# A change to a kernel

A Trainium2 kernel in Tile. Each change is traced through the code before it is run; then its result is given, and at the end why.

## The inputs

From the reference program:

~~~python
D_MODEL = 1024
BATCH = 1
SEQ = 256
DEPTH = 1
CHUNK = 64
CONV_DIM = D_MODEL
CONV_WIDTH = 31
GLA_HEADS = 4
GLA_DK = D_MODEL // 2
GLA_DV = D_MODEL
GLA_HK = GLA_DK // GLA_HEADS
GLA_HV = GLA_DV // GLA_HEADS
GATE_RANK = 16
GATE_TAU = 16.0
N_GROUPS = 8
EXPERTS_PER_GROUP = 8
N_EXPERTS = N_GROUPS * EXPERTS_PER_GROUP
TOP_K = 2
D_EXPERT = D_MODEL // 2
MOE_BLOCK = 128
LN_EPS = 1e-5
RMS_EPS = 1e-6
DEEPNORM_ALPHA = (2.0 * DEPTH) ** 0.25
DEEPNORM_BETA = (8.0 * DEPTH) ** -0.25
IN_SPLITS = (CONV_DIM, CONV_DIM, GLA_DK, GLA_DK, GLA_DV, GLA_DV, GATE_RANK, D_MODEL, D_MODEL)
D_IN_PROJ = sum(IN_SPLITS)
PLE_DIM = 256
EPS = 1e-6
LRU_WIDTH = 1024
LRU_BLOCKS = 8
LRU_BLOCK = LRU_WIDTH // LRU_BLOCKS
LRU_CONV = 4
LRU_C = 8.0
N_HEADS = 8
HEAD_DIM = 128
N_KV_HEADS = 2
GROUP = N_HEADS // N_KV_HEADS
ATTN_WIDTH = N_HEADS * HEAD_DIM
KV_WIDTH = N_KV_HEADS * HEAD_DIM
IDX_HEADS = 8
IDX_DIM = 64
TOPK_MAX = 256
Q_BLOCK = 128
N_BUCKETS = 32
MAX_DISTANCE = 128
D_FF = 3072
def setup_inputs(seed=0):
    out = dict(first_inputs(seed))
    for name, value in second_inputs(seed + 1).items():
        if name != "x":
            out[name + "_2"] = value
    return out
def setup_inputs(seed=0):
    import zlib
    import numpy as np
    out = dict(_drawn_inputs(seed))
    spreads = {}
    factors = {'b_in': 3.885,
     'conv_b': 3.681,
     'conv_ln_g': 2.86,
     'conv_ln_b': 5.34,
     'b_conv_out': 4.132,
     'b_gate_up': 3.554,
     'gla_norm_g': 3.708,
     'b_router_group': 6.873,
     'b_router_expert': 7.423,
     'lru_conv_b_2': 4.165,
     'lru_ba_2': 64.0,
     'lru_bx_2': 43.147,
     'q_norm_2': 8.0,
     'k_norm_2': 8.0,
     'ffn_conv_b_2': 8.0,
     'ple_norm_2': 7.568}
    for name, (base, spread) in spreads.items():
        noise = np.random.default_rng([zlib.crc32(name.encode()), seed]).standard_normal(out[name].shape)
        drawn = base * np.exp(spread * noise) if base else spread * noise
        out[name] = __import__('jax').numpy.asarray(drawn.astype(out[name].dtype))
    for name, factor in factors.items():
        out[name] = (out[name] * factor).astype(out[name].dtype)
    return out
~~~

## The kernel

This version passes the check below. Parts that the changes do not touch are left out, as marked.

~~~python
import math
from contextlib import ExitStack
import numpy as np
import concourse.bass as bass
import concourse.tile as tile
from concourse import mybir
F32 = mybir.dt.float32
F32R = mybir.dt.float32r
I32 = mybir.dt.int32
U32 = mybir.dt.uint32
AF = mybir.ActivationFunctionType
ALU = mybir.AluOpType
AX = mybir.AxisListType
PSUM = bass.MemoryType.PSUM
T = 256
D = 1024
P = 128
KC = D // P
NT = T // P
ALPHA = 2.0 ** 0.25
# ... lines 21 to 23 left out
N_EXP = 64
CAP = 32
N_BLK = 15
N_RING = (4, 1, 5)
# ... lines 28 to 40 left out
VEC = {}
ROW = {}
CON = {}
# ... lines 44 to 49 left out
NVEC = _pack(VEC, [
# ... lines 51 to 53 left out
    ("q_norm", 1), ("k_norm", 1), ("fconv_w", 72), ("fconv_b", 24), ("ln1_b", 8), ("ln1_g", 8), ("mix_norm", 8),
])
NROW = _pack(ROW, [
    ("b_k", 512), ("b_v", 1024), ("b_out", 1024),
    ("ln1_g", 1024), ("ln1_b", 1024), ("ln2_g", 1024), ("ln2_b", 1024),
    ("ffn_norm", 1024), ("ple_norm", 1024), ("b_rt", 72),
])
NCON = _pack(CON, [("ident", 128), ("sl", 128), ("su", 128), ("cind", 2), ("iota", 64), ("causal", 128), ("buck", 384)])
# ... lines 62 to 66 left out
def consts():
# ... lines 68 to 72 left out
    put("ident", np.eye(P))
# ... lines 74 to 85 left out
def layout(inp):
# ... lines 87 to 89 left out
    out["x"] = np.ascontiguousarray(x.reshape(NT, P, D).transpose(1, 0, 2)).reshape(P, NT * D)
    out["xT"] = np.ascontiguousarray(x.T.reshape(KC, P, T).transpose(1, 0, 2)).reshape(P, KC * T)
# ... lines 92 to 104 left out
    out["wsm"] = np.ascontiguousarray(wf.reshape(KC, P, -1).transpose(1, 0, 2)).reshape(P, -1)
# ... lines 106 to 111 left out
    wm = np.empty((N_EXP, 6, P, 2, 1024), np.float32)
    wm[:, 0:4, :, :, 0:512] = g["w1"][0].reshape(N_EXP, 4, 2, P, 512).transpose(0, 1, 3, 2, 4)
    wm[:, 0:4, :, :, 512:1024] = g["w3"][0].reshape(N_EXP, 4, 2, P, 512).transpose(0, 1, 3, 2, 4)
    wm[:, 4:6] = g["w2"][0].reshape(N_EXP, 4, P, 2, 512).transpose(0, 3, 2, 1, 4).reshape(N_EXP, 2, P, 2, 1024)
    out["wm"] = wm.reshape(N_EXP, 6, P, 2048)
# ... lines 117 to 127 left out
    out["wsm2"] = np.ascontiguousarray(w.reshape(KC, P, -1).transpose(1, 0, 2)).reshape(P, -1)
# ... lines 129 to 131 left out
    wp = g["w_ple_proj_2"][0].reshape(2, P, 2, 512).transpose(2, 1, 0, 3).reshape(2, P, D)
    out["wpp"] = np.ascontiguousarray(np.concatenate([wp, np.stack([pT, pT])], 2))
    out["rel"] = np.ascontiguousarray(g["rel_bias_2"])
    vec = {
# ... lines 136 to 141 left out
        "fconv_w": g["ffn_conv_w_2"][0], "fconv_b": g["ffn_conv_b_2"][0], "ln1_b": g["ln1_b"][0], "ln1_g": g["ln1_g"][0], "mix_norm": g["mix_norm_2"][0],
    }
    out["vec"] = np.ascontiguousarray(np.concatenate([_pcol(vec[n]) for n in VEC], 1))
    row = {
        "b_k": b1("k"), "b_v": b1("v"), "b_out": g["b_out"][0],
        "ln1_g": g["ln1_g"][0], "ln1_b": g["ln1_b"][0],
        "ln2_g": g["ln2_g"][0], "ln2_b": g["ln2_b"][0],
        "ffn_norm": g["ffn_norm_2"][0], "ple_norm": g["ple_norm_2"][0],
        "b_rt": np.concatenate([g["b_router_group"][0], g["b_router_expert"][0]]),
# ... lines 151 to 156 left out
class Builder:
    def __init__(self, tc, I, ctx):
        self.tc, self.nc, self.I = tc, tc.nc, I
# ... lines 160 to 162 left out
        self.after, self.ready, self.held = None, [], []
# ... lines 164 to 166 left out
        self.ring = pool(name="ring", bufs=N_RING[0])
        self.small = pool(name="small", bufs=2)
        self.psum = pool(name="psum", bufs=8, space=PSUM)
# ... lines 170 to 173 left out
        self.x1 = self.cpool.tile([P, NT, D], F32, tag="x1", name="x1")
        self.pa, self.pb = pool(name="pa", bufs=1), pool(name="pb", bufs=1)
        self.gain = self.cpool.tile([P, D], F32, tag="gain", name="gain")
    def nm(self, s):
        self.n += 1
        return f"{s}_{self.n}"
    def t(self, pool, shape, tag, dt=F32, bufs=None):
        kw = {} if bufs is None else {"bufs": bufs}
        return pool.tile(shape, dt, tag=tag, name=self.nm(tag), **kw)
    def ps(self):
        return self.t(self.psum, [P, 512], "ps")
    def v(self, name, i=0, n=1):
        o, _ = VEC[name]
        return self.vec[:, o + i:o + i + n]
    def c(self, name):
        o, n = CON[name]
        return self.con[:, o:o + n]
# ... lines 191 to 195 left out
    def spread_row(self, t, name):
        nc = self.nc
        o, w = ROW[name]
        nc.scalar.dma_start(t[0:1, :], self.I["row"][0:1, o:o + w])
        def part(c):
            ps = self.ps()
            nc.tensor.matmul(ps, self.ones[0:1, :], t[0:1, c:c + 512], start=True, stop=True)
            nc.scalar.copy(t[:, c:c + 512], ps)
        return [lambda c=c: part(c) for c in range(0, w, 512)]
    def load_gain(self, name):
        o, w = ROW[name]
        self.nc.sync.dma_start(self.gain, self.I["row"][0:1, o:o + w].to_broadcast([P, w]))
    def load(self, src, pool=None):
        w = self.t(pool or self.ring, [P, 2048], "w")
        self.nc.sync.dma_start(w, src)
        return w
    def next_w(self):
        self.wi += 1
        if self.ready:
            return self.ready.pop(0)
        return self.load(self.W[self.wi - 1])
    def pump(self, n=None):
        if n is None:
            while self.fg or self.bg:
                (self.fg or self.bg).pop(0)()
            return
        if self.fg:
            self.fg.pop(0)()
        for _ in range(min(n, len(self.bg))):
            self.bg.pop(0)()
    def split(self, src, shape, pool, tag="hl"):
# ... lines 227 to 230 left out
        late = lambda i: self.tc.issue_after(self.after[i].ins) if self.after is not None else ExitStack()
        for i in range(n):
            ks = slice(i * shape[1] // n, (i + 1) * shape[1] // n)
            with late(0):
                nc.scalar.copy(hi[:, ks], src[:, ks])
            with late(1):
                nc.vector.tensor_tensor(lo[:, ks], src[:, ks], hi[:, ks].bitcast(F32), ALU.subtract)
        self.pump(self.npump)
        return hi, lo
    def weights(self, k):
        v = lambda a: a.rearrange("p (k c) -> p k c", k=k)
        if self.held:
            hi, lo = self.held.pop(0)
            self.pump(self.npump)
            return v(hi), v(lo)
        return self.split(v(self.next_w()), [P, k, 2048 // k], self.hl)
# ... lines 247 to 254 left out
    def proj_T(self, n, xh, xl, evac, j0=0):
        nc = self.nc
        for j in range(j0, j0 + n):
            whole = self.wi in self.whole
            if not whole:
                hi, lo = self.weights(8)
# ... lines 261 to 282 left out
    def proj_tok(self, nk, xh, xl, evac, ahead=False):
        nc = self.nc
        pss = [self.ps() for _ in range(NT)]
        for kg in range(nk):
            hi, lo = self.weights(4)
# ... lines 288 to 302 left out
    def rpow(self, out, src, scale, eps):
        n = out.shape[-1]
        t = self.t(self.small, [P, n], "rp")
        self.nc.vector.tensor_scalar(t, src, scale, eps, ALU.mult, ALU.add)
# ... lines 307 to 323 left out
    def setup(self):
        nc, I = self.nc, self.I
# ... lines 326 to 328 left out
        self.xt = self.t(self.ring, [P, KC, T], "w")
        w = self.t(self.ring, [P, 2048], "w")
        for h in range(2):
            hs = slice(4 * h, 4 * h + 4)
            nc.sync.dma_start(self.xt[:, hs, :], I["xT"].rearrange("p (k t) -> p k t", k=KC)[:, hs, :])
            nc.sync.dma_start(w[:, h * 1024:(h + 1) * 1024], I["w1"][0][:, h * 1024:(h + 1) * 1024])
        self.ready += [w, self.load(I["w1"][1])]
        self.wsm = self.t(cp, [P, KC, 88], "wsm")
        self.rel = self.t(cp, [32, 8], "rel")
        nc.sync.dma_start(self.wsm, I["wsm"].rearrange("p (k c) -> p k c", k=KC))
# ... lines 339 to 341 left out
        o, n = ROW["b_rt"]
        self.b_rt = self.t(cp, [P, n], "b_rt")
        nc.sync.dma_start(self.b_rt[0:1, :], I["row"][0:1, o:o + n])
    def block1(self):
        nc, I, tc = self.nc, self.I, self.tc
        self.W, self.wi = I["w1"], 0
        ident = self.c("ident")
        with ExitStack() as es:
# ... lines 350 to 353 left out
            s = self.s1 = self.moe_ctx.enter_context(tc.tile_pool(name="s1", bufs=5))
            self.g8 = self.moe_ctx.enter_context(tc.tile_pool(name="g8", bufs=4))
# ... lines 356 to 359 left out
            def q4(shape):
                if not rest:
                    w = self.t(self.g8, [P, 2, 1024], "w")
                    rest.extend([w[:, 0, :], w[:, 1, :]])
                return rest.pop(0).rearrange("p (a b) -> p a b", a=shape[1])
# ... lines 365 to 367 left out
            xh, xl = s8([P, KC, T], F32R), s8([P, KC, T], F32R)
# ... lines 369 to 384 left out
            def dec0():
                ps = self.ps()
                for k in range(KC):
                    r = 32 * (k % 4)
                    nc.tensor.matmul(ps[r:r + 16, :T], self.wsm[:, k, 0:16], xtv[:, k, :], start=(k < 4), stop=(k >= 4),
                                     tile_position=(0, r), skip_group_check=True)
# ... lines 391 to 417 left out
            acc = self.t(self.pa, [P, 8, T], "w")
            cw = VEC["conv_w"][0]
            def tap(m, j):
                wj = self.vec[:, cw + m * CW + j:cw + m * CW + j + 1]
                d = CW - 1 - j
                a = acc[:, m, d:]
# ... lines 424 to 427 left out
            pa = {}
            def ev_g(j, o):
                sg = e2([P, 2, T])
                for i in range(2):
                    m = 2 * j + i
                    nc.scalar.activation(sg[:, i, :], o[:, i, :], AF.Sigmoid, bias=self.v("b_g", m))
                    nc.vector.scalar_tensor_tensor(u[:, m, :], pa[j][:, i, :], self.v("b_a", m), sg[:, i, :], ALU.add, ALU.mult)
                self.bg += [lambda m=m, k=k: tap(m, k) for k in reversed(range(CW)) for m in (2 * j, 2 * j + 1)]
            for i in range(4):
                self.proj_T(1, xh, xl, pa.__setitem__, i)
# ... lines 438 to 457 left out
            vt = self.x1
# ... lines 459 to 464 left out
            def state(t, hp):
                if hp == 0:
                    states.extend([q4([P, 4, 256]) for _ in range(2)])
                pss = [self.ps() for _ in range(2)]
# ... lines 469 to 500 left out
            def outT(t, hp):
# ... lines 502 to 506 left out
                for i in range(4):
                    nc.tensor.transpose(ps[:, i * P:(i + 1) * P], og[:, i * P:(i + 1) * P], ident)
                fs, ts = slice(4 * hp, 4 * hp + 4), slice(t * P, (t + 1) * P)
                y = e2([P, 4, P])
                nc.vector.tensor_tensor(y, ps.rearrange("p (i t) -> p i t", i=4), rT[:, fs, ts], ALU.mult)
                self.split_psum(oh[:, fs, ts], ol[:, fs, ts], y)
            st = lambda t, hp: (lambda: state(t, hp))
            ot = lambda t: [lambda: outT(t, 0), lambda: outT(t, 1)]
            self.fg += [st(0, 0), st(0, 1), nop, lambda: outs(0), st(1, 0), *ot(0), st(1, 1), nop, lambda: outs(1), nop, *ot(1)]
            def gate(b0):
                sg = [q4([P, 4, T]) for _ in range(2)]
                def ev(j, o):
                    for k in range(2):
                        b = b0 + 2 * j + k
                        nc.scalar.activation(sg[j // 2][:, 2 * (j % 2) + k, :], o[:, k, :], AF.Tanh, bias=hb[:, b:b + 1], scale=0.5)
                self.proj_T(4, xh, xl, ev)
                return sg
            self.early = [self.load(I["wm"][0, 0], s), self.load(I["wm"][0, 1], self.pb)]
            sgb = gate(8)
            sga = gate(0)
            while self.fg:
                self.fg.pop(0)()
            self.pump()
            zs = []
            self.conv_norm(acc, s8, q4, g4, zs)
            def ev_go(j, o):
                sv = sgb[j // 2][:, 2 * (j % 2):2 * (j % 2) + 2, :]
                nc.vector.scalar_tensor_tensor(sv, sv, 1.0, o, ALU.add, ALU.mult)
            self.proj_T(4, oh, ol, ev_go)
            self.pump()
            zh, zl = zs
            self.early += [self.load(I["wm"][0, 2 + j], p) for j, p in enumerate((s, s, self.g8))]
            mh, ml = self.t(late, [P, 8, T], "m", F32R), self.t(late, [P, 8, T], "m", F32R)
            def ev_c(j, o):
                sv = sga[j // 2][:, 2 * (j % 2):2 * (j % 2) + 2, :]
                js = slice(2 * j, 2 * j + 2)
                yc = e2([P, 2, T])
                for k in range(2):
                    nc.scalar.activation(yc[:, k, :], o[:, k, :], AF.Identity, bias=self.v("b_co", 2 * j + k))
                nc.vector.scalar_tensor_tensor(sv, sv, 1.0, yc, ALU.add, ALU.mult)
                nc.vector.tensor_tensor(sv, sv, sgb[j // 2][:, 2 * (j % 2):2 * (j % 2) + 2, :], ALU.add)
                nc.scalar.copy(mh[:, js, :], sv)
                nc.vector.tensor_tensor(ml[:, js, :], sv, mh[:, js, :].bitcast(F32), ALU.subtract)
            self.proj_T(4, zh, zl, ev_c)
            self.early.append(self.load(I["wm"][0, 5], self.pa))
            front.close()
            self.ring2 = self.moe_ctx.enter_context(tc.tile_pool(name="ring2", bufs=N_RING[1]))
            x1 = self.x1
            nc.sync.dma_start(x1, I["x"].rearrange("p (t d) -> p t d", t=NT))
# ... lines 556 to 561 stand in the diff
                xc = x1[:, t, c * 512:(c + 1) * 512]
                nc.vector.scalar_tensor_tensor(xc, o, 0.5, xc, ALU.mult, ALU.add)
                self.ln_stats(st, t, c, xc)
            def rbias0():
                ps = self.ps()
                for k in range(KC):
                    nc.tensor.matmul(ps[0:1, :72], self.v("ln1_b", k), self.wsm[:, k, 16:88], start=(k == 0), stop=False)
                nc.tensor.matmul(ps[0:1, :72], self.ones[0:1, 0:1], self.b_rt[0:1, :], start=False, stop=True)
                nc.scalar.copy(self.b_rt[0:1, :], ps[0:1, :72])
            def rbias1():
                ps = self.ps()
                nc.tensor.matmul(ps[:, :72], self.ones[0:1, :], self.b_rt[0:1, :], start=True, stop=True)
                nc.scalar.copy(self.b_rt, ps[:, :72])
            def rscale():
                wr = self.wsm[:, :, 16:88]
                nc.vector.tensor_tensor(wr, wr, self.v("ln1_g", 0, 8).rearrange("p (k o) -> p k o", o=1).to_broadcast([P, KC, 72]), ALU.mult)
            def rcenter():
                ps = self.ps()
                for k in range(KC):
                    nc.tensor.matmul(ps[:, :72], self.ones, self.wsm[:, k, 16:88], start=(k == 0), stop=(k == KC - 1))
                wr = self.wsm[:, :, 16:88]
                nc.vector.scalar_tensor_tensor(wr, ps[:, :72].rearrange("p (o n) -> p o n", o=1).to_broadcast([P, KC, 72]), -1.0 / D, wr,
                                               ALU.mult, ALU.add)
            pl = []
            def xT(c, t):
                ps = self.ps()
                ts = slice(t * P, (t + 1) * P)
                for i in range(4):
                    f = 4 * c + i
                    nc.tensor.transpose(ps[:, i * P:(i + 1) * P], x1[:, t, f * P:(f + 1) * P], ident)
                nc.scalar.copy(x1T[:, 4 * c:4 * c + 4, ts], ps.rearrange("p (i t) -> p i t", i=4))
            def logits(c, t):
# ... lines 594 to 600 stand in the diff
            self.pump()
            rs = [self.t(self.small, [P, 1], "rs1", bufs=2) for _ in range(NT)]
            nb = [self.t(self.small, [P, 1], "nb1", bufs=2) for _ in range(NT)]
            for t in range(NT):
                xT(1, t)
                mv = self.t(self.small, [P, 2], "bmv")
                nc.vector.bn_aggr(mv, st[:, t].rearrange("p a b -> p (a b)"))
# ... lines 608 to 614 stand in the diff
    def conv_norm(self, acc, s8, q4, g4, zs):
        nc = self.nc
        bc = lambda v: v.rearrange("p (o t) -> p o t", o=1).to_broadcast([P, 4, T])
        mean, diag = self.t(g4, [P, T], "mean"), self.t(g4, [P, NT, P], "diag")
        red = [self.t(g4, [P, T], "e", bufs=2) for _ in range(2)]
        over = lambda a: a.rearrange("p m t -> p t m")
        pv, rstd = [], []
        def n1():
            nc.vector.tensor_reduce(red[0], over(acc), AX.X, ALU.add)
        def n1b():
            ps = self.ps()
            nc.tensor.matmul(ps[:, :T], self.ones, red[0], start=True, stop=True)
            nc.scalar.mul(mean, ps[:, :T], 1.0 / D)
            pv.extend([self.ps(), self.ps()])
        def n2(h):
            hs = slice(4 * h, 4 * h + 4)
            nc.vector.tensor_tensor(acc[:, hs, :], acc[:, hs, :], bc(mean), ALU.subtract)
            sq = q4([P, 4, T])
            nc.scalar.activation(sq, acc[:, hs, :], AF.Square)
            nc.vector.tensor_reduce(red[h], over(sq), AX.X, ALU.add)
        def n3():
            for t in range(NT):
                for h in range(2):
                    nc.tensor.matmul(pv[t][:, 0:1], red[h][:, t * P:(t + 1) * P], self.ones[:, 0:1], start=(h == 0), stop=(h == 1))
            for t in range(NT):
                rs = self.t(self.small, [P, 1], "crs")
                self.rpow(rs, pv[t][:, 0:1], 1.0 / D, LN_EPS)
                nc.vector.tensor_scalar(diag[:, t, :], self.c("ident"), rs, None, ALU.mult)
        def n3b():
            ps = self.ps()
            nc.tensor.matmul(ps[:, :T], self.ones, diag.rearrange("p t c -> p (t c)"), start=True, stop=True)
            rstd.append(ps[:, :T])
            zs.extend([s8([P, 8, T], F32R), s8([P, 8, T], F32R)])
        def n4(h):
            zh, zl = zs
            hs = slice(4 * h, 4 * h + 4)
            nc.vector.tensor_tensor(acc[:, hs, :], acc[:, hs, :], bc(rstd[0]), ALU.mult)
            for m in range(4 * h, 4 * h + 4):
                nc.scalar.activation(acc[:, m, :], acc[:, m, :], AF.Silu, bias=self.v("cln_b", m), scale=self.v("cln_g", m))
            nc.scalar.copy(zh[:, hs, :], acc[:, hs, :])
# ... lines 655 to 666 stand in the diff
            room[0] += n
            a = q[:, room[0] - n:room[0]]
            for i, d in enumerate(shape[:1:-1]):
                a = a.rearrange("p (x y) -> p x y", y=d) if i == 0 else a.rearrange("p (x z) y -> p x z y", z=d)
            return a
        pl, rs = self.ln1
        lg = sm([P, NT, 72])
        m8 = sm([P, NT, 8])
# ... lines 675 to 681 stand in the diff
        gl = lg[:, :, 0:8]
        gm, oh, im = sm([P, NT]), sm(B8), sm([P, NT])
        nc.vector.tensor_reduce(gm, gl, AX.X, ALU.max)
        nc.vector.tensor_tensor(oh, gl, last(gm), ALU.is_equal)
        nc.vector.scalar_tensor_tensor(oh, oh, -100.0, io8, ALU.mult, ALU.add)
        nc.vector.tensor_reduce(im, oh, AX.X, ALU.min)
        nc.vector.tensor_tensor(oh, oh, last(im), ALU.is_equal)
        tmp = sm([P, NT, 8, 8])
        for t in range(NT):
            nc.vector.tensor_tensor(tmp[:, t], lg[:, t, 8:72].rearrange("p (g e) -> p e g", g=8),
                                    oh[:, t, :].rearrange("p (o g) -> p o g", o=1).to_broadcast([P, 8, 8]), ALU.mult)
        el, ee, v8 = sm(B8), sm(B8), sm(B8)
        nc.vector.tensor_reduce(el, tmp, AX.X, ALU.add)
        for t in range(NT):
            nc.vector.max(v8[:, t, :], el[:, t, :])
        nc.vector.tensor_copy(m8[:, :, 0:2], v8[:, :, 0:2])
        for t in range(NT):
            nc.vector.match_replace(ee[:, t, :], m8[:, t, :], el[:, t, :], -3.3e38)
        nc.vector.tensor_scalar(ee, ee, -3.3e38, None, ALU.is_equal)
        def spread(out, e, t):
            nc.vector.tensor_tensor(out.rearrange("p (g e) -> p g e", g=8),
                                    oh[:, t, :].rearrange("p (g o) -> p g o", o=1).to_broadcast([P, 8, 8]),
                                    e[:, t, :].rearrange("p (o e) -> p o e", o=1).to_broadcast([P, 8, 8]), ALU.mult)
        for t in range(NT):
            spread(ind[:, t, :], ee, t)
        ps = self.ps()
        nc.tensor.matmul(ps[:, 0:128], sel[:, 0, :], ind.rearrange("p t e -> p (t e)"), start=True, stop=False)
        nc.tensor.matmul(ps[:, 64:128], sel[:, 1, :], ind[:, 0, :], start=False, stop=True)
        nc.vector.scalar_tensor_tensor(self.rk, ps[:, 0:128].rearrange("p (t e) -> p t e", t=NT), 1.0, ind.bitcast(F32), ALU.add, ALU.mult)
        pc = self.ps()
        for t in range(NT):
            nc.tensor.matmul(pc[:, :64], sel[:, 1, :], ind[:, t, :], start=(t == 0), stop=(t == 1))
        d, od, se, w1 = sm([P, NT]), sm([P, NT]), sm([P, NT]), sm([P, NT])
        ex, e1, cnt = sm(B8), sm(B8), sm([P, 64])
        def weights():
            v1, v2 = v8[:, :, 0:1].rearrange("p t o -> p (t o)"), v8[:, :, 1:2].rearrange("p t o -> p (t o)")
            nc.vector.tensor_tensor(d, v2, v1, ALU.subtract)
            nc.vector.tensor_tensor(ex, gl, last(gm), ALU.subtract)
            nc.scalar.activation(d, d, AF.Exp)
            nc.scalar.activation(ex, ex, AF.Exp)
            nc.vector.tensor_tensor(e1, el, last(v1), ALU.is_equal)
            nc.vector.tensor_scalar(od, d, 1.0, -1.0, ALU.subtract, ALU.mult)
            nc.vector.tensor_tensor(e1, e1, last(od), ALU.mult)
            nc.vector.tensor_tensor(e1, e1, last(d), ALU.add)
            nc.vector.tensor_tensor(e1, e1, ee, ALU.mult)
            nc.vector.tensor_reduce(se, ex, AX.X, ALU.add)
            nc.vector.scalar_tensor_tensor(w1, d, 1.0, se, ALU.add, ALU.mult)
            nc.vector.reciprocal(w1, w1)
            nc.vector.tensor_tensor(e1, e1, last(w1), ALU.mult)
            for t in range(NT):
                spread(self.wt[:, t, :], e1, t)
            nc.vector.tensor_copy(cnt, pc[:, :64])
            return cnt
# ... lines 735 to 746 stand in the diff
        nc = self.nc
        cs, n = slice(e0 * CAP, ne * CAP), (ne - e0) * CAP
        def part(k):
            ps = self.ps()
            for t in range(NT):
                nc.tensor.matmul(ps[:, :n], self.x1[:, t, k * P:(k + 1) * P], G[:, t, cs], start=(t == 0), stop=(t == NT - 1))
            if k % 2:
                nc.scalar.activation(xg[:, k, cs], ps[:, :n], AF.Identity, bias=self.v("ln1_b", k), scale=self.v("ln1_g", k))
            else:
                nc.vector.tensor_scalar(xg[:, k, cs], ps[:, :n], self.v("ln1_g", k), self.v("ln1_b", k), ALU.mult, ALU.add)
        return [lambda k=k: part(k) for k in range(KC)]
    def expert(self, wts, xg, c0, ys, r0, q, fill=None, rest=None, pre=()):
        nc = self.nc
        fill = list(fill or [])
        def more(r):
            if fill:
                with self.tc.issue_after(r.ins):
                    fill.pop(0)()
        pre = list(pre)
        for f in pre[:2]:
            f()
        pa = self.ps()
        for k in range(KC):
            for f in pre[k + 2:k + 3]:
                f()
            w = wts[k // 2][:, (k % 2) * 1024:(k % 2 + 1) * 1024]
            for j in range(4):
                r = nc.tensor.matmul(pa[j * 32:(j + 1) * 32, :256], xg[:, k, c0:c0 + CAP], w[:, j * 256:(j + 1) * 256],
                                 start=(k == 0), stop=(k == KC - 1), tile_position=(0, j * 32), skip_group_check=True)
            if k % 2:
                more(r)
        h = self.t(q, [64, 256], "h")
        nc.scalar.activation(h, pa[0:64, :256], AF.Silu)
        nc.vector.tensor_tensor(h, h, pa[64:128, :256], ALU.mult)
        pt = self.ps()
        for i in range(2):
            nc.tensor.transpose(pt[:, i * 64:(i + 1) * 64], h[:, i * P:(i + 1) * P], self.c("ident")[0:64, 0:64])
        hT = self.t(q, [P, 2, 2, CAP], "hT")
        nc.vector.tensor_copy(hT, pt[:, 0:128].rearrange("p (i a c) -> p i a c", i=2, a=2))
        for c in range(2):
            py = [self.ps() for _ in range(2)]
            for k in range(4):
                w = wts[4 + c][:, k * 512:(k + 1) * 512]
                for j in range(4):
                    r = nc.tensor.matmul(py[j % 2][j * 32:(j + 1) * 32, :P], hT[:, k % 2, k // 2, :], w[:, j * P:(j + 1) * P],
                                     start=(k == 0), stop=(k == 3), tile_position=(0, j * 32), skip_group_check=True)
            for j in range(4):
                eng = nc.scalar.copy if j % 2 else nc.vector.tensor_copy
                eng(ys[r0:r0 + CAP, c * 512 + j * P:c * 512 + (j + 1) * P], py[j % 2][j * 32:(j + 1) * 32, :P])
# ... lines 796 to 805 stand in the diff
        wm = self.I["wm"]
        with ExitStack() as es:
            es.enter_context(self.moe_ctx)
            pool = lambda **k: es.enter_context(tc.tile_pool(side="right", **k))
            q = pool(name="mq", bufs=2)
            s = pool(name="ms", bufs=1)
            self.rk = self.t(s, [P, NT, 64], "rk", bufs=1)
            self.wt = self.t(s, [P, NT, 64], "wt", bufs=1)
# ... lines 814 to 834 stand in the diff
                gs = slice(g * 4, (g + 1) * 4)
                G = self.t(s, [P, NT, 4 * CAP], "G")
                W = self.t(s, [P, NT, 4 * CAP], "W")
                ex = lambda a: a.rearrange("p (e o) -> p e o", o=1).to_broadcast([P, 4, CAP])
                Gv = [G[:, t].rearrange("p (e c) -> p e c", c=CAP) for t in range(NT)]
                n0 = 0 if g else 1
                if n0:
                    nc.vector.tensor_tensor(G[:, :, 0:CAP], iota[:, 1:CAP + 1].rearrange("p (o c) -> p o c", o=1).to_broadcast([P, NT, CAP]),
                                            rk[:, :, 0:1].to_broadcast([P, NT, CAP]), ALU.is_equal)
                for t in range(NT):
                    nc.vector.tensor_tensor(Gv[t][:, n0:], iota[:, 1:CAP + 1].rearrange("p (o c) -> p o c", o=1).to_broadcast([P, 4 - n0, CAP]),
# ... lines 846 to 851 stand in the diff
                    w = self.t(self.s1, [P, 2048], "w")
                    WT, ys = w[:, D:D + T], w[:, 0:D]
                def slot_weights():
                    for t in range(NT):
                        nc.vector.tensor_tensor(W[:, t].rearrange("p (e c) -> p e c", c=CAP), Gv[t], ex(wt[:, t, gs]), ALU.mult)
                    ps = self.ps()
                    for t in range(NT):
                        nc.tensor.transpose(ps[:, t * P:(t + 1) * P], W[:, t, :], self.c("ident"))
                    nc.scalar.copy(WT, ps[:, :T])
                if g:
                    for f in self.gather(G, xg, 4):
                        f()
                    slot_weights()
                for i in range(4):
                    e = 4 * g + i
                    wts = [load(wm[e, j]) for j in range(6)]
                    if e == 60:
                        lgb = self.t(self.pa, [P, 2048], "w")
                        lg, lb = lgb[:, 0:D], lgb[:, D:]
                        rows = self.spread_row(lg, "ln2_g") + self.spread_row(lb, "ln2_b")
                    if e == 62:
                        for f in rows:
                            f()
                    fill = rest = None
# ... lines 876 to 895 stand in the diff
                    j = N_BIAS * (e - E_BIAS)
                    if 0 <= j < T:
                        self.early_bias(j, min(N_BIAS, T - j), self.rel)
# ... lines 899 to 906 stand in the diff
            ss, dgs = self.t(self.small, [P, NT, 2], "rss"), []
            for t in range(NT):
                self.ln_stats(st, t, 1, self.acc[t][1])
                self.norm_end(self.x1[:, t, :], self.norm_gain(st, t, self.acc[t], self.x1[:, t, :], lg)[0], lb)
                for c in range(2):
                    last = self.sq_half(ss, t, c)
                dgs.append(self.rms_diag(ss, t))
            self.after = last, None
            r3.close()
            return dgs
    def moe_rest_tables(self, cnt, s):
        nc = self.nc
        f = lambda tag: self.t(s, [P, 64], tag, bufs=1)
        st, en = f("nbs"), f("nbe")
        w = self.t(s, [P, NT, 4 * CAP], "W")
        nb, tmp = w[:, 0, 0:64], w[:, 1, 0:64]
        nc.vector.tensor_scalar(nb, cnt, float(CAP), None, ALU.is_gt)
        for m in range(2, T // CAP):
            nc.vector.tensor_scalar(tmp, cnt, float(CAP * m), None, ALU.is_gt)
            nc.vector.tensor_tensor(nb, nb, tmp, ALU.add)
        nc.vector.tensor_tensor_scan(en, self.ones[:, 0:64], nb, 0.0, ALU.mult, ALU.add)
        nc.vector.tensor_tensor(st, en, nb, ALU.subtract)
        tot = self.t(s, [P, 1], "ntot", I32, bufs=1)
        nc.vector.tensor_copy(tot, en[:, 63:64])
        jc = self.t(s, [P, 1], "jc", bufs=1)
        nc.vector.memset(jc, 0.0)
        return st, en, tot, jc
    def moe_rest(self, tabs, rk, wt, s, q):
        nc, tc = self.nc, self.tc
        st, en, tot, jc = tabs
        iota = self.c("iota")
        total = nc.values_load(tot[0:1, 0:1], min_val=0, max_val=N_BLK)
        with tc.If(total > 0):
            with tc.For_i(0, total, 1):
                S = self.t(s, [P, 64], "rS", bufs=1)
                a = self.t(s, [P, 64], "ra", bufs=1)
                nc.vector.tensor_scalar(S, st, jc, None, ALU.is_le)
                nc.vector.tensor_scalar(a, en, jc, None, ALU.is_gt)
                nc.vector.tensor_tensor(S, S, a, ALU.mult)
                ef = self.t(s, [P, 2], "ref", bufs=1)
                ei = self.t(s, [P, 1], "rei", I32, bufs=1)
                nc.vector.tensor_tensor(a, S, iota, ALU.mult)
                nc.vector.tensor_reduce(ef[:, 0:1], a, AX.X, ALU.add)
                nc.vector.tensor_copy(ei, ef[:, 0:1])
                nc.vector.tensor_scalar(a, st, jc, -1.0, ALU.subtract, ALU.mult)
# ... lines 952 to 957 left out
                for t in range(NT):
                    for i, src in enumerate((rk, wt)):
                        nc.vector.tensor_tensor(a, S, src[:, t, :], ALU.mult)
# ... lines 961 to 965 left out
                e = nc.sync.value_load(ei[0:1, 0:1], min_val=0, max_val=N_EXP - 1)
                wts = [self.load(self.I["wm"][bass.ds(e, 1), j].rearrange("o p c -> (o p) c"), self.s1 if j < 2 else self.ring)
                       for j in range(6)]
                tail = self.t(self.s1, [P, 2048], "w")
                ys, WT = tail[:, 0:D], tail[:, D:D + T]
                xg = tail[:, D + T:D + 2 * T].rearrange("p (k c) -> p k c", k=KC)
# ... lines 972 to 974 left out
                for t in range(NT):
                    nc.tensor.transpose(ps[0:CAP, t * P:(t + 1) * P], Wr[:, t, :], self.c("ident"))
                nc.vector.tensor_copy(WT[0:CAP, :], ps[0:CAP, :T])
                self.expert(wts, xg, 0, ys, 0, q)
                for f in self.combine(WT, ys, CAP):
                    f()
    def early_bias(self, j0, n, rel):
        nc = self.nc
        o, _ = CON["buck"]
        ps = self.ps()
# ... lines 985 to 989 left out
    def sq_half(self, ss, t, c):
        return self.nc.scalar.activation(self.ps(), self.x1[:, t, c * 512:(c + 1) * 512], AF.Square, scale=D ** -0.5, accum_out=ss[:, t, c:c + 1])
# ... lines 992 to 997 left out
    def rms_diag(self, ss, t):
        dg = self.c("buck")[:, t * P:(t + 1) * P]
        self.nc.vector.tensor_scalar(dg, self.c("ident"), self.rms_scale(ss, t), None, ALU.mult)
        return dg
    def rms_T(self, ss, q, hi, lo, t):
        nc = self.nc
        rs = self.rms_scale(ss, t)
        xs = self.t(q, [P, D], "q", bufs=self.nq)
        for b in range(2):
            bs = slice(b * 512, (b + 1) * 512)
            nc.vector.scalar_tensor_tensor(xs[:, bs], self.x1[:, t, bs], rs, self.gain[:, bs], ALU.mult, ALU.mult)
            ps = self.ps()
            for i in range(4):
                f = 4 * b + i
                nc.tensor.transpose(ps[:, i * P:(i + 1) * P], xs[:, f * P:(f + 1) * P], self.c("ident"))
            ks, ts = slice(4 * b, 4 * b + 4), slice(t * P, (t + 1) * P)
            self.split_psum(hi[:, ks, ts], lo[:, ks, ts], ps.rearrange("p (i t) -> p i t", i=4))
    def rms_cols(self, dgs, hi, lo, name):
        nc = self.nc
        pss = [self.ps().rearrange("p (i t) -> p i t", i=2) for _ in range(4)]
        for t in range(NT):
            for k in range(KC):
                nc.tensor.matmul(pss[k // 2][:, k % 2, t * P:(t + 1) * P], self.x1[:, t, k * P:(k + 1) * P], dgs[t], start=True, stop=True)
        for k in range(KC):
# ... lines 1022 to 1042 left out
    def ple(self, c):
        nc = self.nc
        w = self.t(self.ring, [P, 2048], "w")
        nc.sync.dma_start(w[:, 0:1536], self.I["wpp"][c])
        pss = []
        for t in range(NT):
            pss.append(self.ps())
            for k in range(2):
                nc.tensor.matmul(pss[t], w[:, D + k * T + t * P:D + k * T + (t + 1) * P], w[:, k * 512:(k + 1) * 512],
                                 start=(k == 0), stop=(k == 1))
        return pss
    def block2(self, out, dgs):
        nc, I, tc = self.nc, self.I, self.tc
        self.W, self.wi, self.whole = I["w2"], 0, ()
        x = self.x1
        ident = self.c("ident")
        def q4(shape, dt=F32):
            return self.t(qp, shape, "q", dt)
        with ExitStack() as es:
# ... lines 1062 to 1073 left out
            wab = self.load(I["wab"]).rearrange("p (n d) -> p n d", n=16)
            xh, xl = s8([P, KC, T], F32R), s8([P, KC, T], F32R)
            self.after = self.after[0], self.rms_cols(dgs, xh, xl, "mix_norm")[1]
            self.load_gain("ffn_norm")
# ... lines 1078 to 1146 left out
            def ktrans():
                psk = self.ps()
                for t in range(NT):
                    for h in range(2):
                        nc.tensor.transpose(psk[:, h * T + t * P:h * T + (t + 1) * P], kv[:, t, h * P:(h + 1) * P], ident)
                nc.scalar.mul(kT, psk.rearrange("p (h t) -> p h t", h=2), gk)
            bg(knorm)
            qT = self.t(self.pa, [P, 8, T], "w")
            pss = [self.ps() for _ in range(NT)]
# ... lines 1156 to 1173 left out
            wsm2 = self.t(self.ring, [P, KC, 72], "w")
            nc.sync.dma_start(wsm2, I["wsm2"].rearrange("p (k c) -> p k c", k=KC))
            wsh, wsl = self.split(wsm2, [P, KC, 72], self.hl)
            kiT = self.t(at, [P, T], "kiT")
            ps = self.ps()
            for k in range(KC):
                nc.tensor.matmul(ps[0:72, :T], wsh[:, k, :], xh[:, k, :], start=(k == 0), stop=False)
                nc.tensor.matmul(ps[0:72, :T], wsh[:, k, :], xl[:, k, :], start=False, stop=False)
                nc.tensor.matmul(ps[0:72, :T], wsl[:, k, :], xh[:, k, :], start=False, stop=(k == KC - 1))
# ... lines 1183 to 1187 left out
            def wiswap():
                ps = self.ps()
                for t in range(NT):
                    nc.tensor.transpose(ps[:, t * 8:(t + 1) * 8], wiT[64:72, t * P:(t + 1) * P], ident[64:72, 64:72])
# ... lines 1192 to 1227 left out
            def soft(t, h):
# ... lines 1229 to 1239 left out
                sm = self.t(self.small, [P, 1], "asm", bufs=4)
                nc.vector.tensor_reduce(mx, bs, AX.X, ALU.max, negate=True)
                nc.scalar.activation(bs, bs, AF.Exp, bias=mx, accum_out=sm)
                nc.vector.reciprocal(sm, sm)
                nc.vector.tensor_scalar(bs, bs, sm, None, ALU.mult)
                Ls[t, h] = L
            def probT(t, h):
                L = Ls.pop((t, h))
                pt = self.ps()
                for b in range(t + 1):
                    nc.tensor.transpose(pt[:, b * P:(b + 1) * P], L[:, b * P:(b + 1) * P], ident)
# ... lines 1251 to 1259 left out
            sm = [sf[0] + sf[1], pr[0] + pr[1]]
# ... lines 1261 to 1263 left out
            for i in range(8):
                seq += [tp[1][i], sm[0][i]] + sm[1][i - LAG:i - LAG + 1 if i >= LAG else 0]
            for i in range(8, 16):
                seq += [sm[0][i], sm[1][i - LAG]]
            self.bg += seq + sm[1][16 - LAG:]
# ... lines 1269 to 1286 left out
            sgb = [q4([P, 4, T]) for _ in range(2)]
# ... lines 1288 to 1319 left out
            pp = self.t(self.pa, [P, NT, D], "w")
            def ple_norm(c):
                hi, lo = s8([P, KC, T], F32R), s8([P, KC, T], F32R)
# ... lines 1323 to 1329 left out
            self.load_gain("ple_norm")
            inner.close()
            qp = es.enter_context(tc.tile_pool(name="q3", bufs=4))
            sf = es.enter_context(tc.tile_pool(name="sf", bufs=2))
# ... lines 1334 to 1336 left out
            for i in range(12):
                gt = q4([P, 2, T])
                if i % 4 == 0:
                    pl, tg = (s, "s") if i < 8 else (sf, "sf")
                    hh.append(self.t(pl, [P, 8, T], tg, F32R))
                    hl.append(self.t(pl, [P, 8, T], tg, F32R))
# ... lines 1343 to 1380 left out
def kernel(**inputs):
# ... lines 1382 to 1385 left out
    arrays, I = {}, {}
    for name, a in lay.items():
        arrays[f"in_{name}_dram"] = a
        I[name] = nc.dram_tensor(f"in_{name}_dram", a.shape, mybir.dt.from_np(a.dtype), kind="ExternalInput").ap()
    out = nc.dram_tensor("out_0_dram", (1, T, D), F32, kind="ExternalOutput").ap()
# ... lines 1391 to 1398 left out
~~~

## The check

Each version is built for the chip and then run in the instruction-level simulator with its race detector on. The run must end, and the outputs must be finite and agree with the reference within bounds. A version can fail by a data race, a semaphore race, a deadlock, NaN or inf, wrong values, a read of memory that it has not written, or a refusal by the build. The simulator fills memory that was never written with NaN and refuses most reads of bytes that still belong to an earlier tile. Tile gives a tile its slot at its first write; tiles of one tag take their slots in the order in which the code first writes them, while other ready work may be reordered; a deadlock over slots is found when the kernel is built.

## Change 1, to the kernel above

~~~diff
--- before.py
+++ after.py
@@ -556,6 +556,8 @@
             self.load_gain("b_out")
             for t in range(NT):
                 nc.vector.scalar_tensor_tensor(x1[:, t, :], x1[:, t, :], ALPHA, self.gain, ALU.mult, ALU.add)
+            self.load_gain("ln1_b")
+            nc.scalar.mul(self.gain, self.gain, ALPHA)
             x1T = self.t(s, [P, KC, T], "w")
             st = self.t(self.small, [P, NT, 2, 6], "bst", bufs=1)
             def ev_o(c, t, o):
@@ -594,7 +596,8 @@
                 if c == 0:
                     pl.append(self.ps())
                 for k in range(4 * c, 4 * c + 4):
-                    nc.tensor.matmul(pl[t][:, :72], x1T[:, k, t * P:(t + 1) * P], self.wsm[:, k, 16:88], start=(k == 0), stop=(k == KC - 1))
+                    r = nc.tensor.matmul(pl[t][:, :72], x1T[:, k, t * P:(t + 1) * P], self.wsm[:, k, 16:88], start=(k == 0), stop=(k == KC - 1))
+                return r
             self.fg += [rbias0, rscale, rbias1, rcenter, nop, lambda: xT(0, 0), lambda: xT(0, 1), lambda: (logits(0, 0), logits(0, 1))]
             for c in range(2):
                 self.proj_tok(2, mh, ml, lambda t, o: ev_o(c, t, o))
@@ -608,7 +611,12 @@
                 self.rpow(rs[t], mv[:, 1:2], 1.0, LN_EPS)
                 nc.vector.tensor_scalar(nb[t], mv[:, 0:1], rs[t], -1.0, ALU.mult, ALU.mult)
             for t in range(NT):
-                logits(1, t)
+                r = logits(1, t)
+            self.acc = [[self.ps() for _ in range(2)] for _ in range(NT)]
+            with tc.issue_after(r.ins):
+                for t in range(NT):
+                    for c in range(2):
+                        nc.tensor.matmul(self.acc[t][c], ident, self.gain[:, c * 512:(c + 1) * 512], start=True, stop=True)
             for t in range(NT):
                 nc.scalar.activation(x1[:, t, :], x1[:, t, :], AF.Identity, bias=nb[t], scale=rs[t])
             self.ln1 = pl, rs
@@ -655,12 +663,11 @@
             nc.vector.tensor_tensor(zl[:, hs, :], acc[:, hs, :], zh[:, hs, :].bitcast(F32), ALU.subtract)
         n1()
         self.fg += [n1b, lambda: n2(0), lambda: n2(1), n3, n3b, lambda: n4(0), lambda: n4(1)]
-    def route(self, sel, ind):
+    def route(self, q, sel, ind):
         nc = self.nc
         ident = self.c("ident")
         nc.scalar.copy(sel[:, 0, :], self.c("su"))
         nc.scalar.copy(sel[:, 1, :], self.ones)
-        q = self.gain
         room = [0]
         def sm(shape):
             n = int(np.prod(shape[1:]))
@@ -675,7 +682,6 @@
         nc.vector.memset(m8, 3.4e38)
         for t in range(NT):
             nc.vector.scalar_tensor_tensor(lg[:, t, :], pl[t][:, :72], rs[t], self.b_rt, ALU.mult, ALU.add)
-        self.acc = [[self.ps() for _ in range(2)] for _ in range(NT)]
         B8 = [P, NT, 8]
         last = lambda a: a.rearrange("p (t o) -> p t o", o=1).to_broadcast(B8)
         io8 = self.c("iota")[:, 0:8].rearrange("p (o e) -> p o e", o=1).to_broadcast(B8)
@@ -735,12 +741,11 @@
         return weights
     def residual(self, ln):
         nc = self.nc
-        g, b = ln[:, 0:D], ln[:, D:2 * D]
+        g, y = ln[:, 0:D], ln[:, D:2 * D]
         def part(t):
-            nc.vector.scalar_tensor_tensor(self.gain, self.x1[:, t, :], ALPHA, g, ALU.mult, ALU.mult)
-            nc.vector.scalar_tensor_tensor(self.gain, b, ALPHA, self.gain, ALU.mult, ALU.add)
+            nc.vector.scalar_tensor_tensor(y, self.x1[:, t, :], ALPHA, g, ALU.mult, ALU.mult)
             for c in range(2):
-                nc.tensor.matmul(self.acc[t][c], self.c("ident"), self.gain[:, c * 512:(c + 1) * 512], start=False, stop=True,
+                nc.tensor.matmul(self.acc[t][c], self.c("ident"), y[:, c * 512:(c + 1) * 512], start=False, stop=True,
                                  skip_group_check=True)
         return [lambda t=t: part(t) for t in range(NT)]
     def gather(self, G, xg, ne, e0=0):
@@ -796,10 +801,10 @@
             if c == 0 and rest:
                 rest()
         return r
-    def combine(self, WT, ys, rows=P, start=False):
+    def combine(self, WT, ys, rows=P):
         def part(c, t):
             self.nc.tensor.matmul(self.acc[t][c], WT[:rows, t * P:(t + 1) * P], ys[:rows, c * 512:(c + 1) * 512],
-                                  start=start, stop=True, skip_group_check=True)
+                                  start=False, stop=True, skip_group_check=True)
         return [lambda c=c, t=t: part(c, t) for c in range(2) for t in range(NT)]
     def moe(self):
         nc, tc = self.nc, self.tc
@@ -814,21 +819,19 @@
             r3 = es.enter_context(ExitStack())
             ring3 = r3.enter_context(tc.tile_pool(name="ring3", bufs=N_RING[2], side="right"))
             sel = self.t(s, [P, 2, P], "W", F32R)
-            weights = self.route(sel, self.t(s, [P, T], "WT", F32R)[:, 0:P].rearrange("p (t e) -> p t e", t=NT))
+            weights = self.route(self.t(s, [P, D], "ys"), sel, self.t(s, [P, T], "WT", F32R)[:, 0:P].rearrange("p (t e) -> p t e", t=NT))
             rk, wt = self.rk, self.wt
             iota = self.c("iota")
             turn = [self.s1, self.pb, self.s1, self.s1, self.g8, self.pa] + [self.ring2] * N_RING[1] + [self.g8] * 3 \
                 + [self.s1] + [self.ring] * N_RING[0] + [ring3] * N_RING[2] + [self.s1]
             self.nl = 6
-            last = [self.g8] * 4 + [self.ring2, ring3], [self.s1] * 4 + [self.ring] * 2, [ring3] * 4 + [self.ring] * 2
-            last = last[0] + last[1] + last[2] + last[0]
             def load(src):
                 if self.early:
                     return self.early.pop(0)
-                if e >= N_EXP - 4:
-                    return self.load(src, last.pop(0))
                 pool = turn[self.nl % len(turn)]
                 self.nl += 1
+                if pool is self.pa and e >= N_EXP - 4:
+                    pool = ring3
                 return load(src) if pool is self.pb and self.rb is not None else self.load(src, pool)
             self.rb = None
             for g in range(16):
@@ -846,6 +849,8 @@
                                             ex(rk[:, t, gs])[:, n0:], ALU.is_equal)
                 xg = self.t(s, [P, KC, 4 * CAP], "xg")
                 pre = self.gather(G, xg, 1) if n0 else ()
+                if g == 0:
+                    cnt = weights()
                 if g < 15:
                     WT, ys = self.t(s, [P, T], "WT"), self.t(s, [P, D], "ys")
                 else:
@@ -876,20 +881,18 @@
                     if e == N_EXP - 1:
                         fill, comb = self.combine(*late), self.combine(WT, ys)
                         rest = comb[0]
-                        self.moe_rest(tabs, rk, wt, s, q)
                     r = self.expert(wts, xg, i * CAP, ys, i * CAP, q, fill, rest, pre if e == 0 else ())
                     if e == 0:
                         for f in self.gather(G, xg, 4, 1):
                             f()
-                        cnt = weights()
                         slot_weights()
                     if e == 1:
                         tabs = self.moe_rest_tables(cnt, s)
-                    if e == 3:
+                    if e == 9:
                         ln1 = self.t(self.s1, [P, 2048], "w")
-                        ln1_rows = self.spread_row(ln1[:, 0:D], "ln1_g") + self.spread_row(ln1[:, D:], "ln1_b")
-                    if e == 4:
-                        for f in ln1_rows + self.residual(ln1):
+                        ln1_row = self.spread_row(ln1[:, 0:D], "ln1_g")
+                    if e == 10:
+                        for f in ln1_row + self.residual(ln1):
                             f()
                     if e == E_BIAS:
                         self.rb = self.t(self.pb, [P, 8, T], "w")
@@ -899,8 +902,9 @@
                 late = WT, ys
                 if g != 14:
                     with tc.issue_after(r.ins):
-                        for f in [comb[1], comb[2], comb[3]] if g == 15 else self.combine(WT, ys, start=(g == 0)):
+                        for f in comb[1:] if g == 15 else self.combine(WT, ys):
                             f()
+            self.moe_rest(tabs, rk, wt, s, q)
             st = self.t(self.small, [P, NT, 2, 6], "bst", bufs=1)
             for t in range(NT):
                 self.ln_stats(st, t, 0, self.acc[t][0])
~~~

### Trace

1. Hunks in order.
 a. block1: `load_gain("ln1_b")` and a ScalarE `mul` by ALPHA rewrite `self.gain` (SBUF, [P,1024]).
 b. `logits` returns its last matmul.
 c. `self.acc` (4 tiles of tag "ps") is created in block1 and seeded by identity matmuls, `start=True`, 512 columns each.
 d. `route` takes `q` as an argument in place of `self.gain`, and no longer creates `self.acc`.
 e. `residual` writes `y`, the upper half of the ln1 tile, in place of `self.gain`.
 f. `combine` always uses `start=False`.
 g. moe: `q` is a tile of tag "ys" in pool `s`; the `last` list goes, and pa loads for e >= 60 go to ring3.
 h. `cnt = weights()` moves up to g == 0, before `WT, ys`.
 i. `moe_rest` moves behind the groups; the ln1 load moves to e == 9 and its use to e == 10.

2. Gain reuse. Is b_out still needed when ln1_b lands? Its readers are the two `scalar_tensor_tensor(x1[:, t, :], ... self.gain ...)` lines traced before the load, so the DMA gets a WAR wait on them. The `mul` is in place with equal input and output ranges. The seed matmuls read after it: `ident.T @ gain` gives ALPHA*ln1_b, 512 fp32, one bank. This place is sound.

3. Accumulation bits. Each acc tile has its own bank. The seed with `start=True` clears the bank's bits and sets them for all 512 columns on 128 partitions; the Trainium skill's PSUM page states that later matmuls without the flag then add. `combine` and `residual` both use `start=False`. The sum is ALPHA*b + ALPHA*x*g + the expert outputs, the same value as before.

4. PSUM count at the seed. `pl` holds 2 banks and acc 4, leaving 2. In `route`, `lg` reads `pl` first, which frees those 2. The `ps` behind `self.rk` and then `pc` take banks; `pc` is freed by `tensor_copy(cnt, pc[:, :64])` inside `weights()`. The gather parts of `pre` each take a bank and free it by a write to `xg`. From here 4 banks are free for everything other than acc, since acc lives until the final statistics.

5. Scratch `q` in route. The call passes `self.t(s, [P, D], "ys")`, with `s = pool(name="ms", bufs=1)`. Every `sm(...)` is a slice of it: `room[0] += n; a = q[:, room[0] - n:room[0]]`. The capacity is 1024 floats, as gain had. So `lg`, `m8`, `ex`, `e1` and also `cnt = sm([P, 64])` live in the only "ys" slot.

6. Who reads that tile last? `weights()` now runs before the group's `ys` is used, which covers `d`, `ex`, `e1`, `w1`. But it returns `cnt`, a view of the same tile. The reads are in `moe_rest_tables(cnt, s)` at e == 1: `tensor_scalar(nb, cnt, float(CAP), ...)` and then six more for m = 2..7. Thus the old "ys" tile cannot be released until all seven are done.

7. Who wants the slot? At g = 0, `ys = self.t(s, [P, D], "ys")` is a second tile of that tag. Its first write is in expert 0: `eng(ys[r0:r0 + CAP, ...], py[j % 2]...)`, eight copies. These wait for the release in step 6. Before the change `cnt` lay in `self.gain`, outside the "ys" tag, so this wait is new.

8. Could the scheduler simply run the seven `cnt` reads before those copies? They have no data dependency on expert 0. Their output, however, is `nb, tmp = w[:, 0, 0:64], w[:, 1, 0:64]`, with `w = self.t(s, [P, NT, 4 * CAP], "W")`, bufs 1. Tag "W" is first written in the order sel, W of g 0, then this w. So W of g 0 has to be written and released first. Its last readers are the transposes in `slot_weights()`: `nc.tensor.transpose(ps[:, t * P:(t + 1) * P], W[:, t, :], ...)`, whose target is a new "ps" tile.

9. Can that "ps" tile get a bank? Tag order after `pre` is: expert 0 `pa`, `pt`, `py` x2 for c = 0, `py` x2 for c = 1, the 8 gather tiles of `self.gather(G, xg, 4, 1)`, then the slot_weights tile. `pa` is freed by `h`, and `pt` by the `hT` copy. The four `py` tiles are freed only by the copies into `ys`, which are blocked. Banks: acc 4 + py 4 = 8 of 8. The first gather tile therefore has no bank, and slot_weights' tile stands behind it.

10. The cycle: ys copies of expert 0 -> release of old "ys" -> cnt reads -> "W" slot for w -> slot_weights transposes -> a PSUM bank, behind the gather tiles -> release of a `py` -> ys copies of expert 0. Is any edge optional? Reordering ready work does not help, since nothing on the ring is ready. Tiles of tag "ps" cannot overtake one another at first write. Even the c = 0 pair alone cannot be released, because each `py` has copies into the blocked `ys`. Values do not matter here; the cycle is in the static code.

11. WT likewise: `ind` uses tag "WT". Its readers (the two `sel` products, the rk product, the `pc` matmuls) all lie inside `route`, before `slot_weights` writes WT. No cycle arises there.

12. Remaining places. `residual` writes `y` at e == 10, after the `ln1_g` row is spread into the other half; the halves are disjoint and `y` is written before the matmuls read it. The `turn` list has 21 entries, 5 of them s1; ln1 takes one s1 slot for two experts and depends only on older loads. Sending the pa loads to ring3 leaves pa free for `lgb` at e == 60. `moe_rest` at the end needs acc 4 plus py 4 banks, with its own combine after evacuation, and it reads `tabs`, which have their own tags "nbs", "nbe", "ntot" and "jc".

13. Weighing. The arithmetic of the seed and the PSUM flags hold. The certain fault is `cnt` left inside the single "ys" slot while expert 0 needs that slot, closed into a ring by the eight full PSUM banks and the single "W" slot. An overwrite of `cnt` is not expected, because release depends on all accessors. The forecast is a slot deadlock, found while the kernel is built.

Verdict before the run: it deadlocks (chance of passing: 4 in 100).

### Result

The version deadlocked.

~~~text
DeadlockException: Deadlock detected!
Tile w_376_3236 (needed by I-3237, InstDMACopy from kernel.py::210) is waiting for a slot of tag 'w' of pool 'ring2' (bufs=1); all of that tag's slots are held by w_312_2868.
Tile w_389_3331 (needed by I-3332, InstDMACopy from kernel.py::210) is waiting for a slot of tag 'w' of pool 'ring' (bufs=4); all of that tag's slots are held by w_317_2878, w_331_2987, w_332_2989, w_333_2991.
Tile W_328_2967 (needed by I-2968, InstTensorScalarPtr from kernel.py::927) is waiting for a slot of tag 'W' of pool 'ms' (bufs=1); all of that tag's slots are held by W_283_2690.
Tile G_359_3185 (needed by I-3187, InstTensorTensor from kernel.py::848) is waiting for a slot of tag 'G' of pool 'ms' (bufs=1); all of that tag's slots are held by G_282_2689.
Tile ys_286_2712 (needed by I-2804, InstTensorCopy from kernel.py::800) is waiting for a slot of tag 'ys' of pool 'ms' (bufs=1); all of that tag's slots are held by ys_278_2659.
Tile ps_303_2830 (needed by I-2831, InstMatmult from kernel.py::757) is waiting for a slot of tag 'ps' of pool 'psum' (bufs=8); all of that tag's slots are held by ps_271_2635, ps_272_2636, ps_273_2637, ps_274_2638, ps_299_2786, ps_300_2787, ps_301_2808, ps_302_2809.
Tile w_377_3238 (needed by I-3239, InstDMACopy from kernel.py::210) is waiting for a slot of tag 'w' of pool 'g8' (bufs=4); all of that tag's slots are held by w_313_2870, w_314_2872, w_315_2874, w_374_3232.
Tile w_388_3329 (needed by I-3330, InstDMACopy from kernel.py::210) is waiting for a slot of tag 'w' of pool 's1' (bufs=5); all of that tag's slots are held by w_316_2876, w_347_3088, w_348_3090, w_350_3094, w_373_3230.
Tile w_401_3424 (needed by I-3425, InstDMACopy from kernel.py::210) is waiting for a slot of tag 'w' of pool 'ring3' (bufs=5); all of that tag's slots are held by w_334_2993, w_335_2995, w_336_2997, w_345_3084, w_346_3086.
[cut]
~~~

## Trying a fix

Step 10 found this ring: ys_286 waits for ys_278, which is route's scratch holding cnt; W_328 waits for W_283; ps_303 waits behind acc ps_271 to ps_274 and py ps_299 to ps_302. Only cnt outlives weights(), so its bytes must lie outside tag "ys".

~~~diff
--- before.py
+++ after.py
@@ -719,5 +719,5 @@
             nc.tensor.matmul(pc[:, :64], sel[:, 1, :], ind[:, t, :], start=(t == 0), stop=(t == 1))
         d, od, se, w1 = sm([P, NT]), sm([P, NT]), sm([P, NT]), sm([P, NT])
-        ex, e1, cnt = sm(B8), sm(B8), sm([P, 64])
+        ex, e1, cnt = sm(B8), sm(B8), self.gain[:, 0:64]
         def weights():
             v1, v2 = v8[:, :, 0:1].rearrange("p t o -> p (t o)"), v8[:, :, 1:2].rearrange("p t o -> p (t o)")
~~~

The old "ys" tile is then released once weights() ends, which needs nothing of expert 0, so its copies free the py banks. self.gain is idle from the seed matmuls to load_gain("ffn_norm"), and the patch takes no new space. cnt's copy waits for those matmuls. The remaining risk is a second fault in the moved moe_rest or the changed load turn; each six-load window needs at most 4 slots of s1, which fits even with one held. Chance of passing: 82 in 100.

The patched version passed the check.

The run confirms that the build now completes and the simulated outputs pass; the patched version was not run on a chip. It does not test the seeding, the late `moe_rest` or the load order each alone. The patch cures the fault for the check. It gives up a small part of the change, since one scratch slice goes back to `self.gain`, where its copy waits for the seed matmuls. No other printed place needs mending.

## Why change 1 failed

The deciding rule comes from the check: a tile gets its slot at its first write, and the tiles of one tag are first written in code order. A tag with bufs=1 therefore makes its next tile wait for the last reader of any view of the current one. Before the change, `cnt` lay in `self.gain`, outside the tag "ys", so its late readers did not hold back the copies of expert 0.

On a chip. The build stops while the instructions are being ordered, so no program exists and nothing reaches a chip.

The trace in hindsight. Steps 6 to 10 decided it.

One slip is harmless to the cycle: step 9 says "Tag order after `pre` is: expert 0 `pa`, `pt`". `expert` runs `pre[:2]` before `pa = self.ps()` and the other six gather parts after it, and the third of them runs before the first matmul into `pa`. By first write `pa` therefore stands between the third and fourth `pre` tiles.

The recounts hold: seven reads of `cnt`, eight copies, 4 + 4 banks, and 21 turn entries with 5 of s1.

The patched version keeps the seeding of step 3, the e == 10 residual of step 12 and the late `moe_rest`, so the check accepts them together. The failing build itself says nothing about them.

To carry over. When scratch moves into a pool tag, list every view that outlives the helper, including returned ones. For each late reader, check whether the tile it writes can get its slot before the tile that takes over the scratch's slot must be written, counting PSUM banks as well. With bufs=1 that is the tag's next tile.
